# A change to a kernel

A Trainium2 kernel in raw Bass. Each change is traced through the code before it is run; then its result is given, and at the end why.

## The inputs

From the reference program:

~~~python
D_MODEL = 1024
BATCH = 1
SEQ = 512
DEPTH = 1
EPS = 1e-6
ATTN_GROUPS = ((128, 1), (512, 4), (2048, 16))
N_GROUPS = 3
HEADS_PER_GROUP = 8
HEAD_DIM = 64
ATTN_WIDTH = HEADS_PER_GROUP * HEAD_DIM
N_ATTN_HEADS = N_GROUPS * HEADS_PER_GROUP
ATTN_QKV_COLS = N_GROUPS * 3 * ATTN_WIDTH
NUM_BUCKETS = 32
REL_MAX_DISTANCE = 1024
NEG_INF = -1e30
HG_HEADS = 8
HG_DK = D_MODEL // HG_HEADS
HG_DV = D_MODEL // HG_HEADS
HG_WIDTH = HG_HEADS * HG_DV
HG_CHUNK = 32
SPLIT_SIZES = (ATTN_QKV_COLS, ATTN_WIDTH, HG_WIDTH, HG_WIDTH, HG_WIDTH, HG_WIDTH, HG_WIDTH, D_MODEL, D_MODEL)
IN_COLS = ATTN_QKV_COLS + ATTN_WIDTH + 5 * HG_WIDTH + 2 * D_MODEL
DEPTH_2 = 2
GRID_W = 64
CTX_LEN = 256
ROPE_BASE = 10000.0
Q_BLOCK = 128
MLA_HEADS = D_MODEL // 128
MLA_NOPE = 64
MLA_ROPE = 32
MLA_QK = MLA_NOPE + MLA_ROPE
MLA_V = 64
Q_LORA = 3 * D_MODEL // 8
KV_LORA = D_MODEL // 4
MLA_IN = Q_LORA + KV_LORA + MLA_ROPE
CONV_CH = D_MODEL // 2
CONV_K = 31
EVEN_IN = MLA_IN + 2 * CONV_CH
def setup_inputs(seed=0):
    out = dict(first_inputs(seed))
    for name, value in second_inputs(seed + 1).items():
        if name != "x":
            out[name + "_2"] = value
    return out
def setup_inputs(seed=0):
    import zlib
    import numpy as np
    out = dict(_drawn_inputs(seed))
    spreads = {}
    factors = {'norm_w': 3.387,
     'q_norm_w': 8.0,
     'k_norm_w': 8.0,
     'rel_bias': 3.243,
     'lb_fwd': 2.718,
     'lb_bwd': 2.696,
     'hg_norm_w': 6.39,
     'ada_b_2': 3.071,
     'norm1_g_2': 4.514,
     'norm2_g_2': 3.748,
     'mla_q_norm_2': 8.0,
     'mla_w_uq_2': 3.321,
     'mla_kv_norm_2': 8.0,
     'mla_q_g_2': 8.0,
     'mla_k_g_2': 8.0,
     'cv_dw_b_2': 8.0,
     'cv_ln_g_2': 6.342,
     'cv_ln_b_2': 27.902,
     'rw_w2_2': 7.208,
     'rw_a2_2': 3.444,
     'rw_k_k_2': 200.0,
     'rw_k_a_2': 30.043,
     'rw_r_k_2': 3.926,
     'rw_gn_g_2': 64.0,
     'rw_gn_b_2': 200.0,
     'na_q_g_2': 21.482,
     'na_k_g_2': 22.069,
     'na_rpb_2': 25.338,
     'rw_a0_2': 3.941}
    for name, (base, spread) in spreads.items():
        noise = np.random.default_rng([zlib.crc32(name.encode()), seed]).standard_normal(out[name].shape)
        drawn = base * np.exp(spread * noise) if base else spread * noise
        out[name] = jnp.asarray(drawn.astype(out[name].dtype))
    for name, factor in factors.items():
        out[name] = (out[name] * factor).astype(out[name].dtype)
    return out
~~~

## The kernel

This version passes the check below. Parts that the changes do not touch are left out, as marked.

~~~python
from contextlib import ExitStack, contextmanager
import itertools
import math
import numpy as np
import concourse.bass as bass
from concourse import mybir
F32 = mybir.dt.float32
I32 = mybir.dt.int32
U32 = mybir.dt.uint32
ALU = mybir.AluOpType
ACT = mybir.ActivationFunctionType
AX = mybir.AxisListType
P = 128
D = 1024
KT = D // P
SEQ = 512
CTX = 256
NT = SEQ // P
NC = CTX // P
NX = NT + NC
ALLTOK = SEQ + CTX
EPS = 1e-6
# ... lines 23 to 32 left out
HH = 8
HDK = D // HH
# ... lines 35 to 53 left out
NA_H, NA_D, WIN_H, WIN_W = 8, 64, 8, 16
NE = 16
CAP_X = 2 * SEQ // NE
CAP_C = 2 * CTX // NE
class Signal:
    def __init__(self, nc, name):
        self.sem = nc.alloc_semaphore(name)
        self.n = 0
    def one(self):
        self.n += 1
        return 1
    def sixteen(self):
        self.n += 16
        return 16
    def mark(self):
        self.base = self.n
        return self
class Core:
# ... lines 72 to 74 left out
        self.step = Signal(nc, f"step_done_{side}")
        self.landed = Signal(nc, f"data_landed_{side}")
        self.stored = Signal(nc, f"data_stored_{side}")
        self.filled = Signal(nc, f"bank_filled_{side}")
        self.emptied_v = Signal(nc, f"bank_emptied_by_vector_{side}")
        self.emptied_s = Signal(nc, f"bank_emptied_by_scalar_{side}")
        self.link_v = Signal(nc, f"vector_link_{side}")
        self.weights = [Signal(nc, f"weights_landed_{i}_{side}") for i in range(2)]
        self.other = None
        self.ident = None
# ... lines 85 to 87 left out
        self.bank = banks
        self.emptied_by = []
        self.names = 0
    def settle(self, eng):
        eng.wait_ge(self.step.sem, self.step.n)
        eng.wait_ge(self.landed.sem, self.landed.n)
        eng.wait_ge(self.stored.sem, self.stored.n)
        eng.wait_ge(self.filled.sem, self.filled.n)
        eng.wait_ge(self.emptied_v.sem, self.emptied_v.n)
        eng.wait_ge(self.emptied_s.sem, self.emptied_s.n)
    def load(self, dst, src, landed=None):
        q = self.nc.sync
        landed = landed or self.landed
        q.wait_ge(self.step.sem, self.step.n)
        q.wait_ge(self.stored.sem, self.stored.n)
        q.wait_ge(self.filled.sem, self.filled.n)
        q.wait_ge(self.emptied_v.sem, self.emptied_v.n)
        q.wait_ge(self.emptied_s.sem, self.emptied_s.n)
        q.dma_start(dst, src, allow_slow_non_contiguous=True).then_inc(landed.sem, landed.sixteen())
# ... lines 107 to 114 left out
    def scope(self):
        with ExitStack() as es:
            def sb(name, shape, dt=F32, side=None):
                self.names += 1
                return es.enter_context(self.nc.sbuf_tensor(f"{name}_{self.side[0]}{self.names}", list(shape), dt,
                                                            side=side or self.side))
            yield sb
    def begin(self, banks):
        self.settle(self.nc.tensor)
        self.bank = banks
        self.emptied_by = []
# ... lines 126 to 128 left out
        for eng in (nc.sync, nc.vector, nc.scalar):
# ... lines 130 to 133 left out
        for eng in (nc.sync, nc.tensor, nc.vector, nc.scalar):
# ... lines 135 to 137 left out
    def weight_ring(self, width, kt=KT):
# ... lines 139 to 148 left out
def linked(eng, sig, ins):
    ins.then_inc(sig.sem, sig.one())
    eng.wait_ge(sig.sem, sig.n)
def bc(ap, n):
    return bass.AP(ap.tensor, ap.offset, [list(x) for x in ap.ap] + [[0, n]])
def mid(ap, n):
    a = [list(x) for x in ap.ap]
    return bass.AP(ap.tensor, ap.offset, [a[0], [0, n]] + a[1:])
def dram(ap, offset, pattern):
    return bass.AP(ap.tensor, ap.offset + offset, [list(x) for x in pattern])
def load_rows(core, dst, src, offset, n, landed=None):
    core.load(dst, dram(src, offset, [[0, P], [1, n]]), landed)
def load_columns(core, dst, src, offset, tiles, landed=None):
    core.load(dst, dram(src, offset, [[1, P], [P, tiles]]), landed)
def products(core, n, fill, take, who=None, chunks=0, load=None, last_of=None, first_of=None, ready=False, early=(),
             between=None):
    who = who or (lambda i: "v")
    nc = core.nc
    sp, pe, dve, act = nc.sync, nc.tensor, nc.vector, nc.scalar
# ... lines 168 to 178 left out
    for c, (slot, sem, count) in enumerate(early):
        arrived[first_of(c)] = (sem, count)
        core.slot_free[slot] = f0 + last_of(c) + 1
# ... lines 182 to 185 left out
        for ins in load(sp, c, core.ring[slot]):
            ins.then_inc(core.weights[slot].sem, core.weights[slot].sixteen())
        arrived[first_of(c)] = (core.weights[slot].sem, core.weights[slot].n)
        core.slot_free[slot] = f0 + last_of(c) + 1
# ... lines 190 to 201 left out
        bank = core.bank[(g0 + i) % nb]
# ... lines 203 to 231 left out
def copy(core, eng, dst, src):
    if eng is core.nc.scalar:
        return eng.activation(dst, src, ACT.Copy)
    return eng.tensor_copy(dst, src)
# ... lines 236 to 238 left out
    cols = src.shape[-1]
# ... lines 240 to 245 left out
    sp, width = core.nc.sync, core.ring[0].shape[2]
    early = []
# ... lines 248 to 251 left out
        landed = core.weights[slot]
# ... lines 253 to 256 left out
def dense(core, xT, kt, tokens, w, c0, ncols, take, transposed=False, who=None, width=512, ready=True, tiles=None,
          early=(), between=None):
# ... lines 259 to 262 left out
    width = min(width, core.ring[0].shape[2])
# ... lines 264 to 295 left out
    def load(sp, c, slot):
        n = min(width, ncols - c * width)
        return [weight_load(slot[:, :kt, :n], w, kt, c0 + c * width, n)(sp)]
    products(core, len(groups), fill, taken, who or turns, chunks, load,
             lambda c: last[c], lambda c: first[c], ready, early, between)
def transposes(core, jobs, ident, who=None, ready=False):
    def fill(pe, i, bank):
        off = 0
        for src in jobs[i][1]:
            p, f = src.shape[0], src.shape[1]
            ins = pe.transpose(bank[:f, off:off + p], src, ident[:p, :p])
            off += p
        return ins
    def take(eng, i, bank):
        dst, srcs = jobs[i][0], jobs[i][1]
        f, total = srcs[0].shape[1], sum(s.shape[0] for s in srcs)
        src = bank[:f, :total]
        if len(dst.shape) == 3:
            src = src.rearrange("p (a b) -> p a b", b=dst.shape[2])
        if len(dst.shape) == 4:
            src = src.rearrange("p (a b c) -> p a b c", b=dst.shape[2], c=dst.shape[3])
        return copy(core, eng, dst, src)
    products(core, len(jobs), fill, take, who or turns, ready=ready)
def rstd_of(core, ss, n, eps):
    dve, act = core.nc.vector, core.nc.scalar
    step, landed, stored = core.step, core.landed, core.stored
# ... lines 322 to 327 left out
def squares_of_rows(core, sb, x, nt, n, ss):
    act, step = core.nc.scalar, core.step
    junk = sb("squares", [P, n])
    core.settle(act)
    for t in range(nt):
        act.activation(junk[:, :], x[:, t], ACT.Square, accum_out=ss[:, t:t + 1]).then_inc(step.sem, step.one())
        act.wait_ge(step.sem, step.n)
def rms_tokens(core, x, out, nt, n, ss, eps=EPS):
    dve, act = core.nc.vector, core.nc.scalar
    step = core.step
# ... lines 338 to 345 left out
def rms_heads_by_stages(core, x, heads, n, gain, scale=1.0):
    dve, act = core.nc.vector, core.nc.scalar
    step, landed, stored = core.step, core.landed, core.stored
    with core.scope() as sb:
        sq = sb("squares", [P, heads, n])
        ss = sb("square_sums", [P, heads])
# ... lines 352 to 373 left out
def rms_heads(core, x, heads, n, gain, scale=1.0):
# ... lines 375 to 378 left out
    step, landed, stored = core.step, core.landed, core.stored
# ... lines 380 to 390 left out
    half = BUCKETS // 2
# ... lines 392 to 399 left out
REL_N = 896
COLS = (slice(0, 256), slice(256, 384), slice(384, 512))
# ... lines 402 to 443 left out
    half = ROPE // 2
# ... lines 445 to 474 left out
    step = core.step
    with core.scope() as sb:
        w = sb("norm_w", [P, D])
        ss = sb("square_sums", [P, NT])
        junk = sb("squares", [P, D])
# ... lines 480 to 490 left out
        scaled = step.n - NT
# ... lines 492 to 502 left out
def first_attention(core, I, C, X, x_landed, hT, ya, scratch, ahead):
    nc = core.nc
    dve, act = nc.vector, nc.scalar
    step, landed, stored = core.step, core.landed, core.stored
    NQ = NT * AH
    PAIRS = AH // 2
# ... lines 509 to 649 left out
        for g, cols, k in ((0, slice(a, b), slice(k0, k0 + b - a)), (1, COLS[1], q), (2, COLS[2], q)):
# ... lines 651 to 696 left out
        rows = blocks(m % NT)[-1][2]
# ... lines 698 to 723 left out
    for eng in (pe, dve, act):
# ... lines 725 to 738 left out
    for eng in (pe, dve, act, nc.sync):
# ... lines 740 to 742 left out
def merge_groups(core, I, C, flip, sb, hT, top, den, u, ya, gate_landed, ahead):
    nc = core.nc
    pe, dve, act = nc.tensor, nc.vector, nc.scalar
    step = core.step
    merged = Signal(nc, "attention_groups_merged")
    PAIRS = AH // 2
    oT = sb("attendedT", [P, PAIRS, SEQ])
# ... lines 750 to 769 left out
        early = prefetch(core, AW // P, I["w_proj_a"], 0, D)
# ... lines 771 to 793 left out
        gated = core.emptied_s.n
# ... lines 795 to 816 left out
def log_decays(core, I, hT, bounds, z, k, d, early):
    nc = core.nc
    dve = nc.vector
    step = core.step
    W = core.ring[0].shape[2]
# ... lines 822 to 835 left out
    step = core.step
# ... lines 837 to 854 left out
def gated_recurrence(core, I, C, hT, oT, spare, query_w, query_landed, spilled):
    nc = core.nc
    pe, dve, act = nc.tensor, nc.vector, nc.scalar
    step = core.step
    CH = GLA_CHUNK
# ... lines 860 to 1020 left out
def gate_products(core, I, hT, w, out, kept):
    nc = core.nc
    sp, pe, act = nc.sync, nc.tensor, nc.scalar
    landed, copied = (core.weights[1], Signal(nc, "gate_weights_landed_odd")), core.emptied_s
    summed, stored = Signal(nc, "gate_summed"), Signal(nc, "gate_stored")
    PIECE = 2
    bank = core.bank[1]
# ... lines 1028 to 1033 left out
    def load(n):
        if n >= 2:
            sp.wait_ge(summed.sem, n - 1)
        _, off, ct = tiles[n]
        here = landed[n % 2]
        weight_load(slots[n % 2], I["w_in"], KT, off + ct * P, P)(sp).then_inc(here.sem, here.sixteen())
    load(0)
    load(1)
    for n, (j, _, ct) in enumerate(tiles):
        for k0 in range(0, KT, PIECE):
            yield True
            if k0 == 0:
                pe.wait_ge(landed[n % 2].sem, 16 * (n // 2 + 1))
                if n:
                    pe.wait_ge(copied.sem, at + n)
            for k in range(k0, k0 + PIECE):
                ins = pe.matmul(bank[:, :], slots[n % 2][:, k, :], hT[:, k, :], start=k == 0, stop=k == KT - 1)
        ins.then_inc(summed.sem, summed.one())
        if n + 2 < len(tiles):
            load(n + 2)
# ... lines 1054 to 1060 stand in the diff
def beside_recurrence(gates, conditions):
    more = [True, True]
    while any(more):
        for _ in range(2):
            if more[0]:
# ... lines 1066 to 1072 stand in the diff
    with core.scope() as sb:
        hT = sb("hT", [P, KT, SEQ])
        with core.scope() as sb2:
            ya = sb2("attention_out", [P, NT, D])
            spare = X[:, NT:NX, :].rearrange("p t (a b) -> p (t a) b", b=HB * P)
            query_w = X[:, NT:NX, :].rearrange("p t (a b) -> p (t a) b", b=2 * P)
            query_landed, spilled = Signal(nc, "query_weights_landed"), Signal(nc, "attention_branch_stored")
            def ahead():
                weight_load(query_w, I["w_in"], KT, OFF_Q, 2 * P)(sp).then_inc(query_landed.sem, query_landed.sixteen())
            first_attention(core, I, C, X, x_landed, hT, ya, scratch, ahead)
            sp.wait_ge(core.emptied_v.sem, core.emptied_v.n)
            sp.wait_ge(core.emptied_s.sem, core.emptied_s.n)
            sp.dma_start(spill, ya[:, :, :].rearrange("p t (a n) -> p (t a) n", n=SEQ)) \
                .then_inc(spilled.sem, spilled.sixteen())
        with core.scope() as sb2:
            oT = sb2("recurrentT", [P, HH, SEQ])
            with core.beside(6) as other, other.scope() as beside:
# ... lines 1090 to 1097 stand in the diff
    with core.weight_ring(512), core.scope() as sb:
        sq = sb("squares", [P, HH, SEQ])
# ... lines 1100 to 1118 stand in the diff
                                         (ya, spill, ya_landed)):
                    sp.dma_start(dst[:, :, :], src).then_inc(signal.sem, signal.sixteen())
            arrived = core.weights[(slot + c) % 2]
            weight_load(core.ring[(slot + c) % 2][:, :HH, :], I["w_proj_b"], HH, c * width, width)(sp) \
                .then_inc(arrived.sem, arrived.sixteen())
            early.append(((slot + c) % 2, arrived.sem, arrived.n))
            core.chunk += 1
        sp.dma_start(X[:, NT:NX, :], I["ctx_2"][0].rearrange("(t p) d -> p t d", p=P)) \
            .then_inc(context_landed.sem, context_landed.sixteen())
# ... lines 1128 to 1166 stand in the diff
            act.wait_ge(signal.sem, signal.n)
            act.activation(gate[:, :, :], gate[:, :, :], ACT.Sigmoid).then_inc(opened.sem, opened.one())
        pe.wait_ge(core.emptied_v.sem, core.emptied_v.n)
        def take(e, ct, t0, n, ps):
            if ct == 0:
                e.wait_ge(opened.sem, 2)
                e.wait_ge(ya_landed.sem, ya_landed.n)
            here = yb[:, ct, t0:t0 + n]
            linked(e, core.link_v, e.tensor_tensor(ya[:, ct, t0:t0 + n], ya[:, ct, t0:t0 + n], za[:, ct, t0:t0 + n], ALU.mult))
# ... lines 1176 to 1187 stand in the diff
    nc = core.nc
    sp, pe, dve, act = nc.sync, nc.tensor, nc.vector, nc.scalar
    step, emptied, landed = core.step, core.emptied_v, core.weights[0]
    TILES, STRIP = 4, P // 4
    W = TILES * BANK
    per = MOD // W
    blocks = 2 * per
    with core.scope() as sb:
        rows = sb("conditions", [2 * KT, P])
# ... lines 1197 to 1202 left out
        act.activation(rows[:, :], rows[:, :], ACT.Silu).then_inc(step.sem, step.one())
# ... lines 1204 to 1208 left out
        bank = core.bank[0]
# ... lines 1210 to 1212 left out
        kept = Signal(nc, "modulation_kept")
        def load(i):
            block, k = i // KT, i % KT
            if i:
                sp.wait_ge(used.sem, i)
            sp.dma_start(slot[:, :], dram(I["ada_w_2"][block // per], k * P * MOD + block % per * W, [[MOD, P], [1, W]])) \
                .then_inc(landed.sem, landed.sixteen())
            if k == 0:
                if block:
                    sp.wait_ge(kept.sem, kept.n)
                for q in range(TILES):
                    sp.dma_start(mod[q * STRIP:q * STRIP + 2, :],
                                 dram(I["ada_b_2"], block * W + q * BANK, [[0, 2], [1, BANK]])) \
                        .then_inc(biases.sem, biases.sixteen())
        load(0)
        for i in range(blocks * KT):
# ... lines 1229 to 1237 left out
            if k == KT - 1:
                dve.wait_ge(used.sem, used.n)
                dve.wait_ge(biases.sem, 16 * TILES * (block + 1))
                for q in range(TILES):
                    mine = slice(q * STRIP, q * STRIP + 2)
# ... lines 1243 to 1245 left out
                for q in range(TILES):
                    sp.dma_start(mod_dram[block // per, :, block % per * W + q * BANK:block % per * W + (q + 1) * BANK],
                                 mod[q * STRIP:q * STRIP + 2, :]) \
                        .then_inc(kept.sem, kept.sixteen())
# ... lines 1250 to 1273 stand in the diff
        jobs.append((k, 0, 0, NT))
        if nx > NT:
            jobs.append((k, 1, NT, NX))
# ... lines 1277 to 1281 left out
    def take(eng, i, bank):
        k, w, a, b = jobs[i]
        dst, src = hT[:, k, a * P:b * P], bank[:, :(b - a) * P]
        if eng is core.nc.scalar:
            return eng.activation(dst, src, ACT.Identity, bias=cols[:, w, sh, k:k + 1], scale=scale[:, w, k:k + 1])
# ... lines 1287 to 1295 stand in the diff
    with core.scope() as sb:
        y = sb("mixed", [P, 2, BANK])
        junk = sb("squares", [P, D])
        base, turn = core.emptied_v.n, 0
        def take(e, tt, col, n, ps):
            nonlocal turn
            here, turn = y[:, turn % 2, :n], turn + 1
# ... lines 1303 to 1310 stand in the diff
def route(core, I, C, X, layer, nx, cols, sel_dram, row_dram, xs, normed, ahead, ss, router, router_landed):
    nc = core.nc
    dve, act = nc.vector, nc.scalar
    step, landed, stored = core.step, core.landed, core.stored
    parts = [(0, 0, NT, CAP_X)] + ([(1, NT, NX, CAP_C)] if nx > NT else [])
    scale = C["scales"][:, layer, 1]
    with core.scope() as sb:
        xn = sb("normed", [P, nx, D])
        rms_tokens(core, X, xn, nx, D, ss[:, 0:nx])
        sp, pool = nc.sync, nc.gpsimd
        kept, chosen, numbered = (Signal(nc, f"route_{n}_{layer}") for n in ("rows_kept", "slots_stored", "numbers_landed"))
        core.settle(sp)
        for w, a, b, _ in parts:
            sp.dma_start(normed[w].rearrange("(t p) d -> p t d", p=P), xn[:, a:b, :]).then_inc(kept.sem, kept.sixteen())
# ... lines 1325 to 1340 left out
        dve.tensor_tensor(logits[:, :, :], logits[:, :, :], bc(top[:, :], NE), ALU.subtract).then_inc(step.sem, step.one())
# ... lines 1342 to 1352 left out
        gates = sb("gates", [NE, CAP_X + CAP_C])
# ... lines 1354 to 1413 left out
        for eng in (sp, pool, dve, act):
            eng.wait_ge(chosen.sem, chosen.n)
def experts_in_strips(core, I, C, X, layer, mod_dram, sel_dram, xs, sums, ring, sem):
    nc = core.nc
    STRIP = P // 4
# ... lines 1419 to 1424 left out
    turned, copied = (Signal(nc, f"{n}_{layer}") for n in ("hidden_turned", "hidden_copied"))
    out_taken = Signal(nc, f"out_taken_{layer}")
    scattered = [Signal(nc, f"rows_added_{layer}_{i}") for i in range(3)]
    plan, uses, after = [], 0, {}
# ... lines 1429 to 1443 left out
    with core.scope() as sb:
        gate = sb("gates", [P, 2, NE])
# ... lines 1446 to 1453 left out
        with nc.Block() as block:
# ... lines 1455 to 1543 left out
            def _(act):
                core.settle(act)
                def gated(e):
# ... lines 1547 to 1561 left out
            def _(dve):
# ... lines 1563 to 1570 left out
                for j in range(2):
                    dve.tensor_scalar(num[:, j, :], num[:, j, :], 2.0, half_of[:, j:j + 1], ALU.mult, ALU.add) \
                        .then_inc(core.link_v.sem, core.link_v.one())
                dve.wait_ge(core.link_v.sem, core.link_v.n)
                dve.tensor_copy(idx[:, :, :], num[:, :, :]).then_inc(numbered.sem, numbered.one())
                for e in range(NE):
# ... lines 1577 to 1579 left out
                    if e:
                        for signal in scattered:
                            dve.wait_ge(signal.sem, 16 * e)
# ... lines 1583 to 1587 left out
            def _(pool):
                core.settle(pool)
                pool.wait_ge(numbered.sem, 1)
                for e in range(NE):
                    pool.wait_ge(out_taken.sem, e + 1)
                    if e:
                        for signal in scattered:
                            pool.wait_ge(signal.sem, 16 * e)
# ... lines 1596 to 1601 left out
                            .then_inc(scattered[i].sem, scattered[i].sixteen())
        for signal in scattered:
# ... lines 1604 to 1610 stand in the diff
        plan += ([("moe_w1_2", e + 1), ("moe_w3_2", e + 1)] if e + 1 < NE else []) + [("moe_w2_2", e)]
    return plan
def experts_in_tiles(core, I, C, layer, mod_dram, sel_dram, xs, sums, ring, sem):
    nc = core.nc
    S = CAP_X
    HALF = D // 2
    PAIRS = SLOTS // 2
# ... lines 1618 to 1621 left out
    turned, copied = (Signal(nc, f"{n}_{layer}") for n in ("hidden_turned", "hidden_copied"))
# ... lines 1623 to 1631 left out
        g2 = sb("gate_rows", [P, HALF])
        gate = sb("gates", [P, NE])
# ... lines 1634 to 1750 left out
        for eng in (nc.sync, nc.vector):
# ... lines 1752 to 1757 left out
    sp = nc.sync
# ... lines 1759 to 1767 left out
        sem = [Signal(nc, f"expert_weights_{layer}_{r}") for r in range(SLOTS)]
# ... lines 1769 to 1778 left out
        for eng in (sp, nc.gpsimd, nc.vector, nc.scalar):
# ... lines 1780 to 1791 left out
    landed = Signal(core.nc, "conformer_constants_landed")
# ... lines 1793 to 1799 left out
    step = core.step
# ... lines 1801 to 1813 left out
        half = CT * 2
# ... lines 1815 to 1866 left out
        ins = act.activation(outT[:, 0, b:b + m], core.bank[j][:, :m], ACT.Identity, bias=cols[:, 0, 0:1])
# ... lines 1868 to 1871 left out
    step = core.step
# ... lines 1873 to 1886 left out
    sq = h[:, :, 0:ALLTOK]
# ... lines 1888 to 1907 left out
def attend(core, sb, name, units, width, per_head=0, head=None, scales=None, between=None, room=None):
# ... lines 1909 to 1912 left out
        signal.mark() for signal in core.of_attention)
# ... lines 1914 to 2016 left out
    for eng in (pe, dve, act):
# ... lines 2018 to 2031 left out
    for eng in (pe, dve, act, nc.sync):
# ... lines 2033 to 2051 left out
def latent_inputs(core, C, um, small, w, const, landed, project, room, vector_taps, tensor_blocks, norm_stages):
# ... lines 2053 to 2057 left out
    sums, root_q, minus_q, root_k, kr_sums, turning, kr, junk = small
    v, s = Signal(nc, "latent_vector_done"), Signal(nc, "latent_scalar_done")
    half, quarter = ROPE // 2, ROPE // 4
    PAIRS = [(j * half + a * quarter, j * half + (1 - a) * quarter) for j in range(2) for a in range(2)]
# ... lines 2062 to 2112 left out
        products(core, len(jobs), fill, take, by_scalar, ready=True)
# ... lines 2114 to 2145 left out
        products(core, len(jobs), fill, take, by_scalar, ready=True, between=beside)
# ... lines 2147 to 2161 left out
    per = NOPE + MV
# ... lines 2163 to 2233 left out
        products(core, len(jobs), fill, take, by_scalar, ready=True)
# ... lines 2235 to 2247 left out
    for eng in (nc.sync, pe, dve, act):
        eng.wait_ge(v.sem, v.n)
        eng.wait_ge(s.sem, s.n)
def latent_attention(core, C, qT, kT, kv, root_q, minus_q, o, scores, outT, norm_stages):
# ... lines 2252 to 2260 left out
    def scales(n):
# ... lines 2262 to 2269 left out
def even_layer(core, I, C, X, mod_dram, ss):
    nc = core.nc
    with core.scope() as sb:
        catT = sb("mixedT", [P, KT, ALLTOK])
# ... lines 2274 to 2288 left out
        early = prefetch(core, KT, I["ev_w_in_2"][0], MLA_IN, 2 * CONV_CH)
        sb3 = inputs.enter_context(core.scope())
        hT = sb3("hT", [P, KT, ALLTOK])
        tap_rows = sb3("tap_rows", [CONV_K, CONV_CH])
        constants = conformer_constants(core, I, tap_rows, norm)
        latent_landed = Signal(nc, "latent_constants_and_weights_landed")
# ... lines 2295 to 2301 stand in the diff
        early_um = prefetch(core, KT, I["ev_w_in_2"][0], 0, MLA_IN)
        def project(between):
            dense(core, hT, KT, ALLTOK, I["ev_w_in_2"][0], 0, MLA_IN,
                  lambda e, tt, col, n, ps: copy(core, e, um[:, tt, col:col + n], ps), who=lambda i: "s",
# ... lines 2306 to 2310 left out
        with ExitStack() as held:
# ... lines 2312 to 2324 left out
                                  taps_on_vector(other, padded, taps, norm, conv_out),
                                  blocks_on_tensor(other, C, padded, taps, norm, conv_out, diag), stages)
# ... lines 2327 to 2340 stand in the diff
CTX_AT = SEQ + 2
U_WIDE = CTX_AT + CTX
RHO = float(np.exp(-0.5))
CH = 32
# ... lines 2345 to 2351 left out
def rwkv_inputs(core, I, C, hT, U, kkT, vnat, col, taps, pairs, select, early, first_round):
    nc = core.nc
    pe, dve, act = nc.tensor, nc.vector, nc.scalar
    step, link = core.step, core.link_v
    shifted, squared, rooted = (Signal(nc, f"rwkv_{n}") for n in ("tiles_shifted", "keys_squared", "keys_rooted"))
    SPANS = ((0, SEQ), (SEQ, U_WIDE))
    WIDE = 8
    with core.scope() as sb:
# ... lines 2360 to 2368 left out
        def tiles(first, n, free, between=None, early=()):
# ... lines 2370 to 2376 left out
            dense(core, hT, KT, ALLTOK, I["od_w_in_2"][0], first * P, n * P, take, transposed=True, width=256,
                  who=lambda i: "s", early=early,
# ... lines 2379 to 2389 left out
        tiles(RCT, RCT, 0, early=early)
# ... lines 2391 to 2405 left out
        sums = core.emptied_v.n
# ... lines 2407 to 2428 left out
        products(core, len(spans), fill, take, ready=True)
        before = marks(core) + [(shifted.sem, U_TILES - 2 * RCT)]
# ... lines 2431 to 2442 left out
        for eng in (nc.sync, nc.gpsimd, pe):
# ... lines 2444 to 2446 left out
        dst, lhs, rhs, add = jobs[i // 2]
# ... lines 2448 to 2914 left out
def neighbourhood(core, I, C, hT, outT, early, hT_back, bias, after_set_up, beside_inputs, output):
# ... lines 2916 to 2918 left out
    W = NA_H * NA_D
    LOCAL = 2 * P
    bias_landed = [Signal(nc, f"window_bias_landed_{i}") for i in range(2)]
    with core.scope() as sb:
# ... lines 2923 to 2945 left out
        def inputs(between):
            by_scalar = lambda i: "s"
            w, c0 = I["od_w_in_2"][0], RW_IN
            with core.scope() as sb2:
# ... lines 2950 to 2970 left out
                dense(core, hT, KT, ALLTOK, w, c0 + 2 * W, W,
                      lambda e, tt, col, n, ps: copy(core, e, v[:ps.shape[0], tt, :, 0:NA_D],
                                                     ps.rearrange("p (h n) -> p h n", n=NA_D)),
                      who=by_scalar, tiles=[(lambda k, a=a, b=b: hT[:, k, a:b]) for a, b in spans], between=between)
# ... lines 2975 to 2981 left out
        with output():
            with core.scope() as sb2:
# ... lines 2984 to 3014 left out
                transposes(core, jobs, C["ident"])
def odd_layer(core, I, C, X, mod_dram, spill, ss, scratch, by_columns_dram):
    nc = core.nc
    sp, dve, act, pool = nc.sync, nc.vector, nc.scalar, nc.gpsimd
    permuted, hT_back, rows_back, spilled, kept = (Signal(nc, f"odd_{n}") for n in (
        "tokens_permuted", "tokens_back", "rows_back", "rows_spilled", "tokens_kept"))
# ... lines 3021 to 3027 stand in the diff
        room = X[:, :, :].rearrange("p t d -> p (t d)").rearrange("p (k n) -> p k n", k=KT)
        core.settle(sp)
        sp.dma_start(spill, X[:, :, :]).then_inc(spilled.sem, spilled.sixteen())
# ... lines 3031 to 3037 left out
        sp.dma_start(by_columns_dram, room).then_inc(kept.sem, kept.sixteen())
    with core.scope() as sb:
        catT = sb("mixedT", [P, KT, SEQ])
# ... lines 3041 to 3059 left out
        with core.scope() as sb2:
# ... lines 3061 to 3069 left out
            def first_round(before):
                for eng in (sp, nc.tensor, dve, act):
                    past(eng, before)
                    eng.wait_ge(kept.sem, kept.n)
# ... lines 3074 to 3095 left out
            for eng in (sp, nc.tensor, dve, act, pool):
                eng.wait_ge(kept.sem, kept.n)
            core.settle(act)
            act.copy(gate[:, :], U[:, LT_G, 0:SEQ]).then_inc(core.step.sem, core.step.one())
            rwkv(core, I, C, U, kkT, vnat, col, consts, sides, catT[:, 0:4, :], catT[:, 4:8, :], scratch,
                 (sent, signals, side_q), last_round)
        def rows_return():
            core.settle(sp)
            sp.dma_start(X[:, :, :], spill).then_inc(rows_back.sem, rows_back.sixteen())
        @contextmanager
# ... lines 3106 to 3117 stand in the diff
                                                 catT[:, 4:8, :]),
                      output)
        core.ring = None
def program(nc, I, out):
# ... lines 3122 to 3124 left out
    mod_dram = nc.dram_tensor("modulation", (2, 2, MOD), F32).ap()
    sel_dram = nc.dram_tensor("selection", (4, NE * CAP_X), F32).ap()
    row_dram = nc.dram_tensor("selected_rows", (2, NE * CAP_X), U32).ap()
    bias_dram = nc.dram_tensor("bias_of_distance", (AH, REL_N), F32).ap()
    spill = nc.dram_tensor("rows_spilled", (P, NX, D), F32).ap()
    by_columns_dram = nc.dram_tensor("tokensT_by_columns", (P, KT, ALLTOK), F32).ap()
    chunks_dram = [nc.dram_tensor(name, (2 * RH * NCH, CH * CH), F32).ap() for name in ("chunk_matrices", "chunk_inverses")]
    attention_dram = nc.dram_tensor("attention_outT", (P, KT, SEQ), F32).ap()
    gates_dram = [nc.dram_tensor(f"gate_{j}", (P, KT, SEQ), F32).ap() for j in range(3)]
    ident = nc.alloc_sbuf_tensor("identity", [P, P], F32)
    ones = nc.alloc_sbuf_tensor("ones", [P, 2, P], F32)
    X = nc.alloc_sbuf_tensor("rows", [P, NX, D], F32)
# ... lines 3137 to 3151 stand in the diff
    feed_forward(core, I, C, X, 0, NX, mod_dram, sel_dram, row_dram, sums, normed, ss)
    odd_layer(core, I, C, X, mod_dram, spill, ss, chunks_dram, by_columns_dram)
    feed_forward(core, I, C, X, 1, NT, mod_dram, sel_dram, row_dram, out[0], normed, ss)
    nc.sync.wait_ge(core.stored.sem, core.stored.n)
def window_biases(rpb):
# ... lines 3157 to 3159 left out
    cols = [np.clip(j[None] // 8 - shift - i[:, None] // 8 + WIN_W - 1, 0, 2 * WIN_W - 2) for shift in (8, 8, 16)]
# ... lines 3161 to 3177 left out
~~~

## The check

Each version is built for the chip and then run in the instruction-level simulator with its race detector on. The run must end, and the outputs must be finite and agree with the reference within bounds. A version can fail by a data race, a semaphore race, a deadlock, NaN or inf, wrong values, a read of memory that it has not written, or a refusal by the build. The simulator fills memory that was never written with NaN and refuses most reads of bytes that still belong to an earlier tile.

## Change 1, to the kernel above

~~~diff
--- before.py
+++ after.py
@@ -1054,7 +1054,7 @@
         act.wait_ge(summed.sem, n + 1)
         if n:
             act.wait_ge(stored.sem, 16 * n)
-        act.copy(out[:, :], bank[:, :]).then_inc(copied.sem, copied.one())
+        act.activation(out[:, :], bank[:, :], ACT.Copy if j else ACT.Silu).then_inc(copied.sem, copied.one())
         sp.wait_ge(copied.sem, at + n + 1)
         sp.dma_start(kept[j][:, ct, :], out[:, :]).then_inc(stored.sem, stored.sixteen())
     sp.wait_ge(stored.sem, stored.n)
@@ -1066,7 +1066,7 @@
                 more[0] = next(gates, 0)
                 yield True
         more[1] = more[1] and next(conditions, 0)
-def first_block(core, I, C, X, x_landed, scratch, spill, gates, mod_dram):
+def first_block(core, I, C, X, x_landed, scratch, spill, gates, mod_dram, ss):
     nc = core.nc
     sp, dve, act = nc.sync, nc.vector, nc.scalar
     step, landed, stored = core.step, core.landed, core.stored
@@ -1090,8 +1090,8 @@
                 w, rows = beside("gate_weights", [P, KT, 2 * P]), beside("gate_rows", [P, SEQ])
                 weave(gated_recurrence(core, I, C, hT, oT, spare, query_w, query_landed, spilled),
                       beside_recurrence(gate_products(other, I, hT, w, rows, gates), modulation(other, I, C, mod_dram)))
-            branches_merged(core, I, C, X, oT, spill, gates, mod_dram)
-def branches_merged(core, I, C, X, oT, spill, gates, mod_dram):
+            branches_merged(core, I, C, X, oT, spill, gates, mod_dram, ss)
+def branches_merged(core, I, C, X, oT, spill, gates, mod_dram, ss):
     nc = core.nc
     sp, pe, dve, act = nc.sync, nc.tensor, nc.vector, nc.scalar
     step, landed = core.step, core.landed
@@ -1100,19 +1100,23 @@
         gb, za, zb, ya, yb = (sb(name, [P, KT, SEQ]) for name in (
             "gateT", "attention_gateT", "recurrence_gateT", "attention_outT", "merged_outT"))
         w = sb("gain", [P, 1])
-        one_of = sb("one_column_of_ones", [P, 2 * HH - 1])
-        spread = sb("head_to_partitions", [HH, HH, P])
-        rstd = sb("one_by_root", [HH, SEQ])
-        gb_landed, zb_landed, za_landed, ya_landed, context_landed = (Signal(nc, f"{n}_landed") for n in (
-            "recurrent_gate", "recurrence_merge_gate", "attention_merge_gate", "attention_branch", "context_rows"))
+        STRIPS, STRIP = 4, P // 4
+        one_of = sb("columns_of_ones", [P, HH // STRIPS, STRIP])
+        spread = sb("head_to_partitions", [P, HH, P])
+        rstd = sb("one_by_root", [P, SEQ])
+        mod_rows, mod_gains = sb("mod_rows", [2 * 6 * KT, 2, P]), sb("norm_gains", [P, 2, 2, KT])
+        gb_landed, zb_landed, za_landed, ya_landed, context_landed, mod_landed = (Signal(nc, f"{n}_landed") for n in (
+            "recurrent_gate", "recurrence_merge_gate", "attention_merge_gate", "attention_branch", "context_rows",
+            "modulation_rows"))
         squared, summed, shifted, rooted, gated, opened = (Signal(nc, n) for n in (
-            "recurrence_squared", "heads_summed", "statistic_shifted", "statistic_rooted", "gate_ready",
+            "recurrence_squared", "heads_summed", "statistic_shifted", "statistic_rooted", "outputs_gated",
             "merge_gate_ready"))
-        load_columns(core, w[:, :], I["hg_norm_w"], 0, 1)
         width = core.ring[0].shape[2]
         slot = core.chunk % 2
         early = []
         sp.dma_start(gb[:, :, :], gates[0]).then_inc(gb_landed.sem, gb_landed.sixteen())
+        load_columns(core, w[:, :], I["hg_norm_w"], 0, 1, gb_landed)
+        modulation_loaded(core, I, mod_dram, mod_rows, mod_gains, mod_landed)
         for c in range(2):
             if c == 1:
                 for dst, src, signal in ((zb, gates[1], zb_landed), (za, gates[2], za_landed),
@@ -1128,39 +1132,50 @@
         core.settle(act)
         core.settle(dve)
         core.settle(pe)
-        dve.memset(one_of[:, :], 0.0).then_inc(core.link_v.sem, core.link_v.one())
+        dve.memset(one_of[:, :, :], 0.0).then_inc(core.link_v.sem, core.link_v.one())
         dve.wait_ge(core.link_v.sem, core.link_v.n)
-        dve.memset(one_of[:, HH - 1:HH], 1.0).then_inc(shifted.sem, shifted.one())
-        dve.tensor_copy(spread[:, :, :], bc(C["ident"][:HH, :HH], P)).then_inc(shifted.sem, shifted.one())
+        per = HH // STRIPS
+        for j in range(per):
+            dve.memset(one_of[:, j, j:j + 1], 1.0).then_inc(shifted.sem, shifted.one())
+            row = C["ident"][:, :].rearrange("p (s r) -> p s r", r=STRIP)[:, :, j]
+            dve.tensor_copy(spread[:, j * STRIPS:(j + 1) * STRIPS, :], bc(row, P)).then_inc(shifted.sem, shifted.one())
+        prepared = shifted.n
         half = HH // 2
         for a in range(0, HH, half):
             act.activation(sq[:, a:a + half, :], oT[:, a:a + half, :], ACT.Square).then_inc(squared.sem, squared.one())
         bank = core.bank[len(core.emptied_by) % len(core.bank)]
-        pe.wait_ge(shifted.sem, 2)
+        pe.wait_ge(shifted.sem, prepared)
         if len(core.emptied_by) >= len(core.bank):
             pe.wait_ge(*core.emptied_by[-len(core.bank)])
-        core.emptied_by.append((shifted.sem, 3))
-        for h in range(HH):
-            if h % half == 0:
-                pe.wait_ge(squared.sem, h // half + 1)
-            ins = pe.matmul(bank[:HH, :], one_of[:, HH - 1 - h:2 * HH - 1 - h], sq[:, h, :], start=h == 0, stop=h == HH - 1)
+        core.emptied_by.append((shifted.sem, prepared + 1))
+        for j in range(per):
+            pe.wait_ge(squared.sem, j + 1)
+            for q in range(STRIPS):
+                ins = pe.matmul(bank[q * STRIP:(q + 1) * STRIP, :], one_of[:, j, :], sq[:, j * STRIPS + q, :],
+                                start=j == 0, stop=j == per - 1)
         ins.then_inc(summed.sem, summed.one())
+        def gate_outputs(a, b):
+            for h in range(a, b):
+                dve.scalar_tensor_tensor(out=oT[:, h, :], in0=oT[:, h, :], scalar=w[:, 0:1], in1=gb[:, h, :],
+                                         op0=ALU.mult, op1=ALU.mult).then_inc(gated.sem, gated.one())
+        dve.wait_ge(gb_landed.sem, gb_landed.n)
+        dve.wait_ge(squared.sem, 1)
+        gate_outputs(0, half)
         dve.wait_ge(summed.sem, 1)
-        dve.tensor_scalar(rstd[:, :], bank[:HH, :], 1.0 / HDK, EPS, ALU.mult, ALU.add).then_inc(shifted.sem, shifted.one())
-        act.wait_ge(shifted.sem, 3)
+        dve.tensor_scalar(rstd[:, :], bank[:, :], 1.0 / HDK, EPS, ALU.mult, ALU.add).then_inc(shifted.sem, shifted.one())
+        act.wait_ge(shifted.sem, prepared + 1)
         act.activation(rstd[:, :], rstd[:, :], ACT.Sqrt).then_inc(rooted.sem, rooted.one())
-        act.wait_ge(gb_landed.sem, gb_landed.n)
-        act.activation(gb[:, :, :], gb[:, :, :], ACT.Silu).then_inc(gated.sem, gated.one())
+        dve.wait_ge(squared.sem, 2)
+        gate_outputs(half, half + 1)
         dve.wait_ge(rooted.sem, 1)
         dve.reciprocal(rstd[:, :], rstd[:, :]).then_inc(shifted.sem, shifted.one())
-        pe.wait_ge(shifted.sem, 4)
-        dve.wait_ge(landed.sem, landed.n)
+        gate_outputs(half + 1, HH)
+        modulation_turned(core, C, mod_rows, mod_landed)
+        pe.wait_ge(shifted.sem, prepared + 2)
         def take(e, h, bank):
-            linked(e, core.link_v, e.scalar_tensor_tensor(out=oT[:, h, :], in0=oT[:, h, :], scalar=w[:, 0:1],
-                                                          in1=bank[:, :], op0=ALU.mult, op1=ALU.mult))
             if h == 0:
-                e.wait_ge(gated.sem, 1)
-            return e.tensor_tensor(oT[:, h, :], oT[:, h, :], gb[:, h, :], ALU.mult)
+                e.wait_ge(gated.sem, gated.n)
+            return e.tensor_tensor(oT[:, h, :], oT[:, h, :], bank[:, :], ALU.mult)
         products(core, HH, lambda pe, h, bank: pe.matmul(bank[:, :], spread[:, h, :], rstd[:, :], start=True, stop=True),
                  take, ready=True)
         for gate, signal in ((zb, zb_landed), (za, za_landed)):
@@ -1176,12 +1191,23 @@
             linked(e, core.link_v, e.tensor_tensor(here, ps, zb[:, ct, t0:t0 + n], ALU.mult))
             return e.tensor_tensor(here, here, ya[:, ct, t0:t0 + n], ALU.add)
         dense(core, oT, HH, SEQ, I["w_proj_b"], 0, D, take, transposed=True, who=lambda i: "v", early=early)
-        modulation_columns(core, I, C, mod_dram)
+        modulation_scales(core, C, mod_gains)
+        pe.wait_ge(core.emptied_v.sem, core.emptied_v.n)
+        rows_at = core.emptied_v.n
         dense(core, yb, KT, SEQ, I["w_out"], 0, D,
               lambda e, tt, col, n, ps: e.tensor_tensor(X[:, tt, col:col + n], X[:, tt, col:col + n],
-                                                        ps, ALU.add), who=lambda i: "v", ready=False)
-        for eng in (act, dve):
+                                                        ps, ALU.add), who=lambda i: "v", ready=True)
+        for eng in (act, dve, sp):
             eng.wait_ge(context_landed.sem, context_landed.n)
+        act.wait_ge(opened.sem, opened.n)
+        junk = sq[:, 0:2, :].rearrange("p a b -> p (a b)")
+        for t in [*range(NT, NX), *range(NT)]:
+            if t < NT:
+                act.wait_ge(core.emptied_v.sem, rows_at + (D // width - 1) * NT + t + 1)
+            if t == NT - 1:
+                root_table(core, C)
+            act.activation(junk, X[:, t], ACT.Square, accum_out=ss[:, t:t + 1]).then_inc(step.sem, step.one())
+            act.wait_ge(step.sem, step.n)
 SH1, SC1, G1, SH2, SC2, G2 = range(6)
 MOD = 6 * D
 def modulation(core, I, C, mod_dram):
@@ -1250,24 +1276,28 @@
             if i + 1 < blocks * KT:
                 load(i + 1)
         sp.wait_ge(kept.sem, kept.n)
-def modulation_columns(core, I, C, mod_dram):
+def modulation_loaded(core, I, mod_dram, rows, g, signal):
+    for layer in range(2):
+        core.load(rows[:, layer, :], mod_dram[layer].rearrange("w (j p) -> (w j) p", p=P), signal)
+        for j, name in enumerate(("norm1_g_2", "norm2_g_2")):
+            load_columns(core, g[:, layer, j, :], I[name], layer * D, KT, signal)
+def modulation_turned(core, C, rows, signal):
+    core.nc.tensor.wait_ge(signal.sem, signal.n)
+    core.nc.vector.wait_ge(signal.sem, signal.n)
+    transposes(core, [(C["cols"][:, layer].rearrange("p w j k -> p (w j k)"), [rows[:, layer, :]]) for layer in range(2)],
+               C["ident"])
+def modulation_scales(core, C, g):
     dve, step = core.nc.vector, core.step
     cols, scales = C["cols"], C["scales"]
-    with core.scope() as sb:
-        rows = sb("mod_rows", [2 * 6 * KT, 2, P])
-        g = sb("norm_gains", [P, 2, 2, KT])
-        for layer in range(2):
-            core.load(rows[:, layer, :], mod_dram[layer].rearrange("w (j p) -> (w j) p", p=P))
-            for j, name in enumerate(("norm1_g_2", "norm2_g_2")):
-                load_columns(core, g[:, layer, j, :], I[name], layer * D, KT)
-        transposes(core, [(cols[:, layer].rearrange("p w j k -> p (w j k)"), [rows[:, layer, :]]) for layer in range(2)],
-                   C["ident"])
-        core.settle(dve)
-        for layer in range(2):
-            for j, sc in enumerate((SC1, SC2)):
-                linked(dve, core.link_v, dve.tensor_scalar(scales[:, layer, j], cols[:, layer, :, sc, :], 1.0, None, ALU.add))
-                dve.tensor_tensor(scales[:, layer, j], scales[:, layer, j], mid(g[:, layer, j, :], 2), ALU.mult) \
-                    .then_inc(step.sem, step.one())
+    dve.wait_ge(core.emptied_s.sem, core.emptied_s.n)
+    for layer in range(2):
+        for j, sc in enumerate((SC1, SC2)):
+            linked(dve, core.link_v, dve.tensor_scalar(scales[:, layer, j], cols[:, layer, :, sc, :], 1.0, None, ALU.add))
+            dve.tensor_tensor(scales[:, layer, j], scales[:, layer, j], mid(g[:, layer, j, :], 2), ALU.mult) \
+                .then_inc(step.sem, step.one())
+def root_table(core, C):
+    act, step = core.nc.scalar, core.step
+    act.activation(core.root[:, :], C["ident"][:, 0:1], ACT.Sqrt).then_inc(step.sem, step.one())
 def modulated(core, xn, hT, scale, cols, sh, ident, nx=NX):
     jobs = []
     for k in range(KT):
@@ -1287,9 +1317,11 @@
         return eng.tensor_scalar(dst, src, scale[:, w, k:k + 1], cols[:, w, sh, k:k + 1], ALU.mult, ALU.add)
     products(core, len(jobs), fill, take, lambda i: "v" if i // (2 if nx > NT else 1) % 2 == 0 else "s")
 def gate_rows(core, mod_dram, layer, g):
+    landed = Signal(core.nc, f"gate_rows_landed_{layer}")
     for which in range(g.shape[1]):
-        load_rows(core, g[:, which, :], mod_dram, (layer * 2 + which) * MOD + G1 * D, D)
-def gated_output(core, catT, w, X, mod_dram, layer, tokens, ss, g, early):
+        load_rows(core, g[:, which, :], mod_dram, (layer * 2 + which) * MOD + G1 * D, D, landed)
+    return landed
+def gated_output(core, catT, w, X, mod_dram, layer, tokens, ss, g, early, gates_landed, C):
     dve, act = core.nc.vector, core.nc.scalar
     step, link = core.step, core.link_v
     nt = tokens // P
@@ -1303,8 +1335,12 @@
             linked(e, link, e.tensor_tensor(here, ps, g[:, tt // NT, col:col + n], ALU.mult))
             return e.tensor_tensor(X[:, tt, col:col + n], X[:, tt, col:col + n], here, ALU.add)
         core.settle(act)
+        for eng in (core.nc.sync, dve):
+            eng.wait_ge(gates_landed.sem, gates_landed.n)
         dense(core, catT, KT, tokens, w, 0, D, take, who=lambda i: "v", ready=False, early=early)
         for t in range(nt):
+            if t == nt - 1:
+                root_table(core, C)
             act.wait_ge(core.emptied_v.sem, base + (D // core.ring[0].shape[2] - 1) * nt + t + 1)
             act.activation(junk[:, :], X[:, t], ACT.Square, accum_out=ss[:, t:t + 1]).then_inc(step.sem, step.one())
             act.wait_ge(step.sem, step.n)
@@ -1604,7 +1640,8 @@
             nc.sync.wait_ge(signal.sem, signal.n)
             nc.vector.wait_ge(signal.sem, signal.n)
             nc.scalar.wait_ge(signal.sem, signal.n)
-        core.load(X[:, :, :], sums.rearrange("(t p) d -> p t d", p=P))
+        for t in range(NX):
+            core.load(X[:, t, :], sums[t * P:t * P + P, :], core.x_landed[t])
 def tile_plan():
     plan = [("moe_w1_2", 0), ("moe_w3_2", 0)]
     for e in range(NE):
@@ -2295,7 +2332,6 @@
         latent_constants(core, I, *const, w_q, w_kv, latent_landed)
         with core.scope() as sb4:
             xn = sb4("normed", [P, NX, D])
-            squares_of_rows(core, sb4, X, NX, D, ss)
             rms_tokens(core, X, xn, NX, D, ss)
             modulated(core, xn, hT, C["scales"][:, 0, 0], C["cols"][:, 0], SH1, C["ident"])
         conformer_inputs(core, I, C, hT, padded[:, :, :], taps[:, :, :], tap_rows, constants, early)
@@ -2327,14 +2363,14 @@
             rows = um[:, 0:4, :].rearrange("p t n -> p (t n)")[:, 0:2 * D].rearrange("p (w n) -> p w n", w=2)
             w = I["ev_w_out_2"][0]
             with core.weight_ring(256):
-                gate_rows(core, mod_dram, 0, rows)
+                gates_landed = gate_rows(core, mod_dram, 0, rows)
                 early = prefetch(core, KT, w, 0, D)
                 o = padded[:, :, :].rearrange("p c n -> p (c n)")[:, 0:NX * MH * MV].rearrange("p (t n) -> p t n", n=MH * MV)
                 scores = w_or_scores[:, 0:4 * ALLTOK].rearrange("p (r n) -> p r n", n=ALLTOK)
                 latent_attention(core, C, made[0], made[1], made[2], small[1], small[2], o, scores, catT[:, 0:4, :], stages)
                 for eng in (nc.sync, nc.tensor, nc.vector, nc.scalar):
                     eng.wait_ge(tail.sem, tail.n)
-                gated_output(core, catT, w, X, mod_dram, 0, ALLTOK, ss, rows, early)
+                gated_output(core, catT, w, X, mod_dram, 0, ALLTOK, ss, rows, early, gates_landed, C)
 RCT = RD // P
 LT_W, LT_A, LT_G = 3 * RCT, 3 * RCT + 1, 3 * RCT + 2
 U_TILES = RW_IN // P
@@ -3021,7 +3057,16 @@
     def normed(hT):
         with core.scope() as sb3:
             xn = sb3("normed", [P, NX, D])
-            squares_of_rows(core, sb3, X, NX, D, ss)
+            junk = sb3("squares", [P, D])
+            core.settle(act)
+            for t in range(NX):
+                act.wait_ge(core.x_landed[t].sem, core.x_landed[t].n)
+                dve.wait_ge(core.x_landed[t].sem, core.x_landed[t].n)
+                sp.wait_ge(core.x_landed[t].sem, core.x_landed[t].n)
+                if t == NX - 1:
+                    root_table(core, C)
+                act.activation(junk[:, :], X[:, t], ACT.Square, accum_out=ss[:, t:t + 1]).then_inc(core.step.sem, core.step.one())
+                act.wait_ge(core.step.sem, core.step.n)
             rms_tokens(core, X, xn, NX, D, ss)
             modulated(core, xn, hT, C["scales"][:, 1, 0], C["cols"][:, 1], SH1, C["ident"])
     def keep_rows_and_columns(hT):
@@ -3106,12 +3151,12 @@
         def output():
             with core.scope() as sb3:
                 rows = sb3("gate_rows", [P, 1, D])
-                gate_rows(core, mod_dram, 1, rows)
+                gates_landed = gate_rows(core, mod_dram, 1, rows)
                 early = prefetch(core, KT, I["od_w_out_2"][0], 0, D)
                 yield
                 for eng in (dve, act, sp):
                     eng.wait_ge(rows_back.sem, rows_back.n)
-                gated_output(core, catT, I["od_w_out_2"][0], X, mod_dram, 1, SEQ, ss, rows, early)
+                gated_output(core, catT, I["od_w_out_2"][0], X, mod_dram, 1, SEQ, ss, rows, early, gates_landed, C)
         bias = U_room[:, 2 * KT * BANK:2 * KT * BANK + 6 * (2 * P + CTX)].rearrange("p (i e n) -> p i e n", i=2, e=3)
         neighbourhood(core, I, C, later_hT, catT[:, 4:8, :], early, hT_back, bias, rows_return,
                       lambda other: rwkv_outputs(other, I, C, col, pairs, select, gate, catT[:, 0:4, :],
@@ -3137,15 +3182,17 @@
     C = {"ident": ident, "ones": ones, "cols": nc.alloc_sbuf_tensor("mod_columns", [P, 2, 2, 6, KT], F32),
          "scales": nc.alloc_sbuf_tensor("norm_scales", [P, 2, 2, 2, KT], F32)}
     ss = nc.alloc_sbuf_tensor("sums_of_squares", [P, NX], F32)[:, :]
-    x_landed = [Signal(nc, f"rows_landed_{t}") for t in range(NT)]
+    core.x_landed = [Signal(nc, f"rows_landed_{t}") for t in range(NX)]
+    x_landed = core.x_landed[0:NT]
     for t in range(NT):
         nc.sync.dma_start(X[:, t, :], I["x"][0, t * P:t * P + P, :]).then_inc(x_landed[t].sem, x_landed[t].sixteen())
     core.load(ident[:, :], I["ident"])
     core.ident = ident
+    core.root = nc.alloc_sbuf_tensor("root_of_one", [P, 1], F32)
     core.of_attention = [Signal(nc, f"later_attention_{n}") for n in (
         "scores_filled", "scores_taken", "max_ready", "exp_done", "transposed", "transposed_taken_v", "transposed_taken_s",
         "values_filled", "values_taken")]
-    first_block(core, I, C, X, x_landed, bias_dram, attention_dram, gates_dram, mod_dram)
+    first_block(core, I, C, X, x_landed, bias_dram, attention_dram, gates_dram, mod_dram, ss)
     even_layer(core, I, C, X, mod_dram, ss)
     sums = nc.dram_tensor("row_sums", (ALLTOK, D), F32).ap()
     normed = [nc.dram_tensor(name, (rows, D), F32).ap() for name, rows in (("normed_rows", SEQ), ("normed_context", CTX))]
~~~

### Trace

1. The diff, in order.
- `gate_products`: the PSUM evacuation becomes Silu for `j == 0`, Copy otherwise.
- `first_block` and `branches_merged` gain `ss`.
- `branches_merged` tiles: `one_of` [P,2,32], `spread` [P,8,P], `rstd` [P,SEQ], `mod_rows`, `mod_gains`; new signal `mod_landed`; `w` now lands on `gb_landed`.
- Head sums go to four 32-partition strips of one bank; `shifted` counts are renumbered; gating moves ahead of the rstd product.
- `modulation_columns` is split into loaded, turned and scales; `w_out` becomes `ready=True`; sums of squares of `X` are taken at the end.
- `root_table` writes `core.root`.
- `gate_rows` uses its own signal, awaited in `gated_output`.
- `experts_in_strips` loads `X` in six pieces on `core.x_landed[t]`.
- `even_layer` drops `squares_of_rows`; `odd_layer` inlines it with waits.
- `program` makes six `x_landed` signals and `core.root`.

2. Silu. `kept[j]` with j=0 is `gates[0]`, which fills `gb`. The removed `act.activation(gb..., ACT.Silu)` applied the same function to the same values. `zb` and `za` still receive raw copies and get their Sigmoid later. Silu is therefore applied once, and ScalarE may read PSUM.

3. Head sums. With STRIPS=4 and per=2, j=0, q=0..3 writes partitions 0, 32, 64 and 96 from heads 0..3 with `start=True`; j=1 adds heads 4..7 with `stop=True`. `one_of[:, j, j]` is 1, so head j*4+q lands on row 32q+j. Does the start of q=1 clear q=0's bits? The Trainium skill's PSUM page says a first matmul clears the bank only over the quadrants it writes, so the four groups stay independent. Each output starts on a legal column tile, and all 128 rows are written.

4. Order on that bank. `squared >= 1` covers heads 0..3 and `>= 2` heads 4..7, matching j. Only the last matmul increments `summed`; the skill's TensorE page states that matmuls complete in program order, so the count covers all eight. Unused rows hold 0, become EPS, then 1e-3 after Sqrt and 1000 after the reciprocal: finite.

5. `spread`. `row` is `ident[p, 32s+j]`, [P,4], copied to heads 4j..4j+3. Head 4j+s selects partition 32s+j, the row of step 3. The last head, 7, selects 97 = 3*32+1. Other rows, 1000 in the unused ones, are multiplied by 0, which adds nothing.

6. `shifted` counts. Two memsets and two copies give `prepared` = 4. `tensor_scalar` makes 5, which is both the ACT wait and the `emptied_by` entry; the reciprocal makes 6, and PE waits `prepared + 2` = 6. All increments come from VectorE. The first whole-tile memset is waited through `link_v` before the ones are written.

7. Gating. Could `gate_outputs(0, half)` overwrite `oT` before ScalarE has squared it? `dve.wait_ge(squared.sem, 1)` covers heads 0..3, and value 2 precedes head 4 and everything after. `gb` and `w` both increment `gb_landed`, total 32, and the wait is for 32. The take waits `gated` = 8 before its first multiply. The product order (w, gate, rstd) differs only in rounding.

8. Modulation. Six loads add 96 to `mod_landed`; PE and VectorE wait for all 96, so both `mod_rows` and `mod_gains` have landed. The loads sit on SP before the weight prefetch and wait only on totals from earlier work, so no cycle arises: PE, then VectorE, then ScalarE each wait on something already queued. `mod_dram` is complete because `modulation` ends with `sp.wait_ge(kept.sem, kept.n)`.

9. `modulation_scales` replaced `settle(dve)` with one wait on `emptied_s`. Who wrote `cols`? The transposes, turned between VectorE and ScalarE. ScalarE's share is covered. VectorE's own copy precedes many `linked` waits in the rstd product's successor, the `w_proj_b` dense; each waits for a later VectorE instruction, and the skill describes that queue as strict FIFO. The copy is behind those waits.

10. `w_out` with `ready=True`. `yb` is read by PE after `pe.wait_ge(core.emptied_v.sem, core.emptied_v.n)`, which covers every take. Weights still use their arrival signals, and banks their `emptied_by`.

11. Squares of `X`. Rows 4 and 5 go first, after `context_landed`. Row t then waits `rows_at + (1024//512 - 1)*4 + t + 1`: for t=0, rows_at+5; for t=3, rows_at+8, the last of eight takes. `junk` overlays `sq`; PE's reads of `sq` ended before `summed`, which precedes `shifted` = 5 that ScalarE has waited on. Does `step` mix engines? VectorE adds 4 in the scales and ScalarE waits for the total including those 4, so no partial count passes early. A later VectorE increment in `even_layer` is in omitted lines; `gated_output` ends with the same loop.

12. Dropped `squares_of_rows` in `even_layer`. `ss` columns 0..5 were all written in step 11 and `X` is unchanged in the printed lines. `rms_tokens` is also called in `route` with no such block in front, so its body, omitted, does not lean on it there.

13. `gate_rows`. Data lands on a private signal; VectorE, the only reader of `g`, waits on its full count before the dense. Both callers pass `gates_landed` and `C`.

14. `X` reload. `core.landed` no longer covers it. Pieces 0..3 reach 32 and pieces 4, 5 reach 16; `normed` makes ScalarE, VectorE and SP wait each `.n`. The spill by SP reads `X` afterwards if `normed` is called first, which the omitted call lines decide. ScalarE's square of row t follows its wait for t.

15. `root_table`. The input is identity column 0, values 0 and 1; the output tile exists before `first_block`. Its `step` increment is followed by a Square and a wait on the total. Argument order matches the definition.

16. Space. The rows and gains tiles were scoped inside the same peak before; net growth is some 200 bytes. Five more semaphores are allocated; the total cannot be formed from printed lines.

17. Weighing. No fault was met on any printed line. The riskiest new access is the row square of `X` against the `w_out` takes, closed by `rows_at + (D // width - 1) * NT + t + 1`; next is the `X` reload, closed by the three waits in `normed`. The forecast is that the version passes, with residual doubt on omitted lines around `step` and `X`.

Verdict before the run: it passes the check (chance of passing: 80 in 100).

### Result

The version failed with a data race.

~~~text
RaceCondition: Single-core race (core 0)
WRITE(head_to_partitions_l83) without proper synchronization with prior op READ(bias_then_mod_r6) that updates modulation_kept to 336, but this WRITE only waited on modulation_kept >= 320. The prior op is SDMA packets on HWDGE queue of SP (qSPDynamicHW) engines 0,1 (#196 on engine 0).
Prior Instruction I-5873 :  SP DMACopy wait:S[bank_emptied_by_vector_right]>=25 out=[dt.float32@modulation_set+16384:[[6144, 2], [1, 512]]] in=[dt.float32@bias_then_mod_r6_set:[[512, 2], [1, 512]]] queue=qSPDynamicHW mode=Copy oob_is_err=True cce_op=AluOpType.bypass single_packet=False ant_dge_precooked=True  update:S[modulation_kept]+=16
Current Instruction I-5984 : DVE TensorCopy out=[dt.float32@head_to_partitions_l83_set:[[1024, 128], [1, 512]]] in=[dt.float32@identity_set:[[128, 128], [32, 4], [0, 128]]]  update:S[statistic_shifted]++1
~~~

## Trying a fix

The write is VectorE's `tensor_copy` into `spread`; the read is an SP store of `mod` in `modulation`. With `MOD` 6144 and `W` 2048 there are 6 blocks, each adding 4*16 = 64 to `modulation_kept`. VectorE's wait, 320, covers five blocks; the store reaching 336 is the first of the sixth. Only SP waits for all 384. Before the change the `w` load followed that SP wait and raised `landed`, so `core.settle(dve)` ordered VectorE behind it. Passing `gb_landed` to `load_columns` cut that link, likewise for ScalarE and TensorE. Moving the call behind the `gb` DMA also took from that DMA the `step`, `stored`, `filled` and `emptied` waits in `core.load`. A repair can again supply the order behind SP's wait for all 384. Restoring this call's signal and place does so.

~~~diff
--- before.py
+++ after.py
@@ -1115,6 +1115,6 @@
         slot = core.chunk % 2
         early = []
+        load_columns(core, w[:, :], I["hg_norm_w"], 0, 1)
         sp.dma_start(gb[:, :, :], gates[0]).then_inc(gb_landed.sem, gb_landed.sixteen())
-        load_columns(core, w[:, :], I["hg_norm_w"], 0, 1, gb_landed)
         modulation_loaded(core, I, mod_dram, mod_rows, mod_gains, mod_landed)
         for c in range(2):
~~~

The three settles again wait for a DMA issued after SP has seen 384, so the last stores precede every later write of the compute engines. `w` is covered by `core.settle(dve)`, and `gb_landed.n` becomes 16 by its own counter. No space or semaphore is added, and no cycle arises, since SP reaches the load without these engines' later work. The doubt is a second fault in the moved row loads or squares, which the first stop may have hidden. Chance of passing: 73 in 100.

The patched version failed with a semaphore race.

~~~text
SemaphoreRace: DVE (I-6235) waits for semaphore $100 step_done_left >= 118, which can be met by Activation (I-6331) (incremented it to 115) and also by DVE (I-6225) (incremented it to 119): on hardware the wait may pass after either.
~~~

### A second try, on top of the first

The first fault is gone, and this is another one that it hid. The counts fit a base of 114: `modulation_scales` lets VectorE add four to `step`, so 118 is the total in the code. After it ScalarE squares row 4, but has waited only for `context_landed` and `opened`. Its increment can come first and make 115; then VectorE's four end at 119, the value given for I-6225. VectorE's wait I-6235 for 118, likely in a left-out line of the `w_out` products, may pass after the third. The change moved the squares here without the settle of `squares_of_rows`. ScalarE's increments must follow the counted ones, so it has to wait for `step.n` before the loop. The mirror case would be a VectorE increment in `even_layer` ahead of ScalarE's row waits; VectorE waits for the total after the loop.

~~~diff
--- before.py
+++ after.py
@@ -1201,4 +1201,5 @@
             eng.wait_ge(context_landed.sem, context_landed.n)
         act.wait_ge(opened.sem, opened.n)
+        act.wait_ge(step.sem, step.n)
         junk = sq[:, 0:2, :].rearrange("p a b -> p (a b)")
         for t in [*range(NT, NX), *range(NT)]:
@@ -1209,4 +1210,5 @@
             act.activation(junk, X[:, t], ACT.Square, accum_out=ss[:, t:t + 1]).then_inc(step.sem, step.one())
             act.wait_ge(step.sem, step.n)
+        dve.wait_ge(step.sem, step.n)
 SH1, SC1, G1, SH2, SC2, G2 = range(6)
 MOD = 6 * D
~~~

ScalarE now adds to `step` only after VectorE's four increments, so the wait for 118 can no longer be met with one of them missing. The second wait puts later VectorE increments behind the squares. Neither makes a cycle: the scales need nothing from the squares, and the squares need only the takes already queued on VectorE. No space or count is added. The doubt is a further fault in the `X` reload or in left-out lines of `even_layer`. Chance of passing: 73 in 100.

The patched version passed the check.

The runs confirm both causes: restoring the `w` load removed the data race, and the `step` waits removed the semaphore race; the patched version was not run on a chip. The patch cures both, giving up `w` on `gb_landed` and the square of row 4 before or beside the scales. The place before the `gb` DMA and the `dve.wait_ge` after the loop were not tested alone; the latter guards left-out lines and may add more order than needed. "the squares need only the takes already queued on VectorE" leaves out `context_landed` and, with the patch, the four increments of the scales.

## Why change 1 failed

The first rule comes from the code: an engine may reuse SBUF bytes only once it is ordered behind the DMA that reads them.

The second rule is about counts. An increment that a wait did not count is safe when it is ordered after the wait, or after the increments that the wait counted; when ordered after neither, it races if the wait can also be met with it in place of a counted one. Before the change, `squares_of_rows` ran `core.settle(act)` ahead of its first increment, which put ScalarE behind the four of the scales.

A run on a chip could give wrong values from the first fault: the Trainium skill's DMA page gives only the completion semaphore as proof that a transfer is done, so a late store could send overwritten values to `mod_dram`.

The trace in hindsight. Step 8 stopped short. It quoted `sp.wait_ge(kept.sem, kept.n)` only to show that `mod_dram` is complete, and did not ask which engines know that the SBUF source has been read. Step 1 recorded "`w` now lands on `gb_landed`", but step 7 checked only that the consumers of `gb` and `w` wait for 32. No step listed what else the old load into `core.landed` ordered through the settles.

Step 11 asked whether `step` mixes engines and answered "no partial count passes early". That was false. It looked at ScalarE's waits for the total, which come after ScalarE's own increments, and not at a VectorE wait that counts the four of the scales while ScalarE's first increment is free to come before them.

Step 17 was false in its forecast of a pass. It ranked the row square of `X` as the riskiest new access, but weighed only its data against the `w_out` takes and not its count on `step`. The recounts in steps 3 to 6 and the 96 of step 8 hold.

To carry over. When a DMA's completion is moved to another signal, list every engine that waited on the old signal and what that wait ordered indirectly, including an earlier DMA's reads of SBUF that a new tile may reuse. When increments of a shared signal are moved, check that each one is ordered after every earlier wait on that signal or after the increments that the wait counted.
